# A change to a kernel

A Trainium2 kernel in Tile. Each change is traced through the code before it is run; then its result is given, and at the end why.

## The inputs

From the reference program:

~~~python
D_MODEL = 1024
BATCH = 1
SEQ = 256
DEPTH = 2
CHUNK = 64
EPS = 1e-6
ROPE_BASE = 10000.0
RET_HEADS = 4
RET_DIM = 128
RET_VDIM = 128
ATT_HEADS = 8
ATT_DIM = 64
ATT_LEFT_CHUNKS = 8
REL_CLIP = 128
REL_SIZE = CHUNK - 1 + REL_CLIP + 1
SB_HEADS = 16
SB_DIM = 64
SB_BLOCK = 128
N_EXPERTS = 16
N_GROUPS = 4
TOP_K = 2
D_EXPERT = 512
N_EVEN = (DEPTH + 1) // 2
N_ODD = DEPTH // 2
RET_W = RET_HEADS * RET_DIM
RET_VW = RET_HEADS * RET_VDIM
ATT_W = ATT_HEADS * ATT_DIM
EVEN_IN = 2 * RET_W + 2 * RET_VW + 3 * ATT_W
EVEN_MIX = RET_VW + ATT_W
EVEN_SPLITS = (RET_W, 2 * RET_W, 2 * RET_W + RET_VW, 2 * RET_W + 2 * RET_VW,
               2 * RET_W + 2 * RET_VW + ATT_W, 2 * RET_W + 2 * RET_VW + 2 * ATT_W)
SB_W = SB_HEADS * SB_DIM
ODD_IN = 3 * SB_W
HEAD_DIM = 64
ROPE_DIM = HEAD_DIM // 4
ROPE_THETA = 500000.0
Q_BLOCK = 128
FOX_HEADS = D_MODEL // (2 * HEAD_DIM)
NSA_HEADS = D_MODEL // (2 * HEAD_DIM)
NSA_KV_GROUPS = 2
NSA_HPG = NSA_HEADS // NSA_KV_GROUPS
def setup_inputs(seed=0):
    out = dict(first_inputs(seed))
    for name, value in second_inputs(seed + 1).items():
        if name != "x":
            out[name + "_2"] = value
    return out
def setup_inputs(seed=0):
    import zlib
    import numpy as np
    out = dict(_drawn_inputs(seed))
    spreads = {}
    factors = {'att_q_norm_g': 8.0,
     'att_k_norm_g': 3.837,
     'ev_cmp_pos_k_2': 29.431,
     'ev_cmp_pos_v_2': 4.089,
     'od_lambda_2': 8.0,
     'od_subln_g_2': 64.0,
     'att_rel_bias': 3.241}
    for name, (base, spread) in spreads.items():
        noise = np.random.default_rng([zlib.crc32(name.encode()), seed]).standard_normal(out[name].shape)
        drawn = base * np.exp(spread * noise) if base else spread * noise
        out[name] = __import__('jax').numpy.asarray(drawn.astype(out[name].dtype))
    for name, factor in factors.items():
        out[name] = (out[name] * factor).astype(out[name].dtype)
    return out
~~~

## The kernel

This version passes the check below. Parts that the changes do not touch are left out, as marked.

~~~python
import math
from collections import deque
from contextlib import ExitStack, contextmanager
import numpy as np
import concourse.bass as bass
import concourse.tile as tile
from concourse import mybir
from concourse._compat import with_exitstack
F32 = mybir.dt.float32
F32R = mybir.dt.float32r
BF16 = mybir.dt.bfloat16
I32 = mybir.dt.int32
# ... lines 13 to 17 left out
P = 128
D = 1024
S = 256
# ... lines 21 to 37 left out
_INS = [
    "x", "c", "ada_w", "ada_b", "norm1_g", "norm2_g", "even_w_in", "even_w_out", "att_q_norm_g",
    "att_k_norm_g", "att_rel_bias", "odd_w_in", "odd_w_out", "router_w", "router_b", "exp_w_gate",
    "exp_w_up", "exp_w_down", "mem_2", "positions_2", "sandwich_g_2", "mem_norm_g_2", "ev_w_in_2",
# ... lines 42 to 46 left out
def _pack(parts):
    offs, cols, n = {}, [], 0
    for name, a in parts:
# ... lines 50 to 53 left out
        cols.append(full)
        n += a.shape[1]
    return np.ascontiguousarray(np.concatenate(cols, axis=1)), offs
def shape_constants():
# ... lines 58 to 67 left out
        ("before", np.tile(np.concatenate([np.arange(4)[None, :] > np.arange(4)[:, None],
                                           np.arange(4)[None, :] < np.arange(4)[:, None]], axis=1).reshape(1, 32), (P, 1))),
# ... lines 70 to 72 left out
        ("slots", np.tile(np.arange(1, 257), (P, 1))),
# ... lines 74 to 87 left out
    t = np.arange(S)
# ... lines 89 to 107 left out
class Net:
    def __init__(self, ctx, tc, I, C, ko, fo):
        self.tc, self.nc, self.I, self.C = tc, tc.nc, I, C
# ... lines 111 to 113 left out
        self.gp = en(tc.tile_pool(name="gp", bufs=1))
        self.ring = en(tc.tile_pool(name="ring", bufs=RING))
        self.hl = en(tc.tile_pool(name="hl", bufs=HL))
        self.sp = en(tc.tile_pool(name="sp", bufs=2))
        self.htp = en(tc.tile_pool(name="ht", bufs=1))
        self.turn, self.nload = [self.ring] * RING, 0
        self.ps = en(tc.tile_pool(name="ps", bufs=8, space=PSUM))
# ... lines 121 to 124 left out
        self.stream, self.split_units, self.raws, self.live, self.hold = deque(), deque(), {}, 0, False
# ... lines 126 to 132 left out
    def phase(self, name, ring=0, shared=False):
# ... lines 134 to 151 left out
        t = self.ps.tile([P, 512], dt, tag="bk", name=name)
# ... lines 153 to 163 left out
        ps = self.bank([P, 4, P], name="warm")
# ... lines 165 to 177 left out
    def load(self, src):
        if len(src.shape) == 4:
            raw = self.slot([P, src.shape[2], src.shape[3]])
# ... lines 181 to 183 left out
        return self.fetch(self.slot([P, src.shape[0] // P, src.shape[1]]), src)
    def slot(self, shape):
        pool = self.turn[self.nload % len(self.turn)]
        self.nload += 1
        return pool.tile(shape, F32, tag="hTlo" if pool is self.htp else "w", name="w")
# ... lines 189 to 202 left out
    def plan_rows(self, W, ks=None):
        nk, n = W.shape[0] // P, W.shape[1]
        kr, ku = self.cut_rows(nk, n)
        for k in ks or range(0, nk, ku):
            k1 = k // kr * kr
            self.stream.append((W, (W.tensor.name, W.offset, k1), W[P * k1:P * (k1 + kr), :], (slice(None), slice(k - k1, k - k1 + ku))))
    def plan_cols(self, W):
        for b in range(W.shape[1] // P):
            c0 = 256 * (b // 2)
            self.stream.append((W, (W.tensor.name, W.offset, c0), W[:, c0:c0 + 256],
                                (slice(None), slice(None), slice(128 * (b % 2), 128 * (b % 2) + 128))))
    def plan_out(self, W, order=None, halves=()):
        nk = W.shape[0] // P
        kr = min(nk, 4)
        for k1 in (order or range(0, nk, 2))[::kr // 2]:
            for c in range(2):
                for k0 in range(0, kr, 2):
# ... lines 220 to 222 left out
                    self.stream.append((W, (W.tensor.name, W.offset, k1, c), src,
                                        (slice(None), slice(k0, k0 + 2))))
    def plan_ffn(self, l):
        def raw(w, f):
# ... lines 227 to 231 left out
            self.stream.append((W, (w, l, c0), src, sl))
        for w in ("ffn_wg_2", "ffn_wu_2"):
            for k in (0, 4):
                W = self.I[w][l]
                self.stream.append((W, (w, l, 0), W[:, 0:256], (slice(None), slice(k, k + 4))))
# ... lines 237 to 242 left out
    def plan(self, on):
        I = self.I
# ... lines 245 to 251 left out
        if on("moe0"):
            self.stream.append(None)
# ... lines 254 to 260 left out
        if on("moe1"):
            self.stream.append(None)
# ... lines 263 to 287 left out
    def split_ahead(self, n):
        if self.hold:
            n = 1 if n > AHEAD else self.pre
        while len(self.split_units) < n and self.stream and self.stream[0] is not None \
# ... lines 292 to 295 left out
            self.split_units.append((W, self.wsplit(self.raws[key][sl])))
# ... lines 297 to 333 left out
    def later(self, n, f):
        self.late.append([n, f])
# ... lines 336 to 348 left out
    def along(self, work, rate=1.0):
        self.light.append([work, 0.0, rate])
# ... lines 351 to 380 left out
    def lin_rows(self, hT, W, evac):
# ... lines 382 to 385 left out
        for t in range(2):
            ps = self.bank([P, n], name="lin")
            for k0 in range(0, nk, ku):
                if t == 0:
                    units.append(self.unit(W))
# ... lines 391 to 427 left out
    def hT_tiles(self):
        return (self.htp.tile([P, KD, S], F32R, tag="hThi", name="hThi"),
                self.htp.tile([P, KD, S], F32R, tag="hTlo", name="hTlo"))
# ... lines 431 to 435 left out
        ps = self.bank([P, 4, P], name="tr")
# ... lines 437 to 439 left out
    def norm_cols(self, ps, hT, t, k0, A=None, B=None, both=False):
# ... lines 441 to 511 left out
    def spread(self, ap, rs, scale=1.0):
        ps = self.bank([P, S], name="rsb")
# ... lines 514 to 516 left out
        R = ap.tile([P, S], F32, name="rsb")
        self.nc.scalar.activation(R, ps, AF.Copy, scale=scale)
# ... lines 519 to 529 left out
        ps = self.bank([P, n, P], name="trr")
# ... lines 531 to 542 left out
        nc, I = self.nc, self.I
# ... lines 544 to 567 left out
    def biases(self):
        I = self.I
        v = self.sp.tile([P, P], F32, tag="e2", name="v1")
# ... lines 571 to 575 left out
        ps = self.bank([P, P], name="vt")
        self.tr(ps, v)
        self.nc.vector.tensor_copy(c, ps)
    def vectors(self, ap):
        nc, I = self.nc, self.I
# ... lines 581 to 606 left out
        mk = self.sp.tile([P, 4 * P], F32, tag="e2", name="mk")
# ... lines 608 to 614 left out
    def ada_start(self):
        self.modc, self.moda, self.gate = [], [], {}
        for l in range(2):
            self.modc.append(self.gp.tile([P, 6, 8], F32, name=f"modc{l}"))
            self.moda.append(self.gp.tile([P, 2, 8], F32, name=f"moda{l}"))
# ... lines 620 to 623 left out
    def ada_load(self, n):
        for l, w, half in list(self.ada_todo)[:n]:
            self.ada_raw.extend(self.ada_part(l, w, half, r) for r in range(2))
# ... lines 627 to 630 left out
        nc, I = self.nc, self.I
# ... lines 632 to 684 left out
    def out_start(self, oT, W, ks, parts, order=None):
# ... lines 686 to 728 left out
    def add_gated(self, gate):
        nc = self.nc
        def done(t, ps):
            for c in range(2):
                tmp = self.sp.tile([P, 512], F32, tag="gt" if t else "e2", name="gt2")
# ... lines 734 to 738 left out
    def post_norm(self, ps, t, gbc, rs=None, out=None):
# ... lines 740 to 746 left out
        for c in range(2):
            tmp.append(self.sp.tile([P, 512], F32, tag="e2", name="gt2"))
# ... lines 749 to 767 left out
    def add_mask(self, ps, mask, stop=True):
# ... lines 769 to 772 left out
        ps = [self.bank([P, 384], name="sc") for _ in qk]
# ... lines 774 to 777 left out
    def att_rows(self, ap, ps, more=None, mask=None, scale=1.0, tag=""):
# ... lines 779 to 793 left out
    def p_T(self, ap, p, bufs=2):
        ps = self.bank([P, 384], name="pT")
# ... lines 796 to 806 left out
    def weights_rows(self, ap, ps, more=None, mask=None, gate=None):
# ... lines 808 to 815 left out
    def both(self, o, pT, vs, first=True, last=True):
        for j, (oc, pc) in enumerate(((slice(0, 256), slice(0, 256)), (slice(128, 256), slice(256, 384)))):
            for b in range(2):
                self.nc.tensor.matmul(o[64 * b:64 * b + 64, oc], vs[b][:, j, :], pT[b][:, pc], start=first and j == 0,
                                      stop=last and j == 1, tile_position=(0, 64 * b))
# ... lines 821 to 824 left out
        nc, I = self.nc, self.I
# ... lines 826 to 842 left out
    def mixer0(self):
        nc, I = self.nc, self.I
        W = I["even_w_in"][0]
        fo = self.fo
        with self.phase("m0") as ap:
            oT = ap.tile([P, KD, S], F32R, name="oTh"), ap.tile([P, KD, S], F32R, name="oTl")
# ... lines 849 to 885 left out
            def rotated(dst):
                def evac(t, ps):
                    v = ps.rearrange("p (h two d) -> p h two d", h=4, two=2)
                    t1 = self.sp.tile([P, 4, 2, 64], F32, tag="e1", name="e1")
                    t2 = self.sp.tile([P, 4, 2, 64], F32, tag="e2", name="e2")
# ... lines 891 to 904 left out
            def normed(i, g, scale):
                def evac(t, ps):
# ... lines 907 to 913 left out
                    qn = self.sp.tile([P, 8, 64], F32, tag="e2", name="e2")
                    nc.vector.tensor_tensor(qn, ps.rearrange("p (h d) -> p h d", h=8),
                                            r.unsqueeze(2).to_broadcast([P, 8, 64]), op=ALU.mult)
                    if not att:
                        att["qk"] = self.sp.tile([P, 2, 4, S], F32, tag="xn", name="aqk", bufs=1)
# ... lines 919 to 964 left out
            self.todo.extend([gates, lin(hT, cols(4), normed(0, self.c2[:, 121:122], 0.125)), keys])
# ... lines 966 to 980 left out
            for t in range(2):
# ... lines 982 to 986 left out
                g = self.sp.tile([P, 4, 128], F32, tag="e2", name="e2")
# ... lines 988 to 999 left out
            self.todo.extend([values, self.out_start(oT, I["even_w_out"][0], 6, [(0, 0), (0, 1), (1, 0)])])
# ... lines 1001 to 1017 left out
            def out(j):
                self.need(values)
                o = self.bank([P, S], name="ao")
# ... lines 1021 to 1045 left out
    def moe(self, l):
        nc, I, tc = self.nc, self.I, self.tc
# ... lines 1048 to 1050 left out
        with self.phase(f"moe{l}", MOE_RING, True) as mp:
            self.table("sigmoid_and_others")
            self.pending = None
# ... lines 1054 to 1098 left out
            def rank(val, n, nm):
                c = self.sp.tile([P, n, 4, 8], F32, tag="gt", name=nm + "c")
                own = val.unsqueeze(3).to_broadcast([P, n, 4, 4])
                other = val.unsqueeze(2).to_broadcast([P, n, 4, 4])
                V.tensor_tensor(c[:, :, :, 0:4], other, own, op=ALU.is_gt)
                V.tensor_tensor(c[:, :, :, 4:8], other, own, op=ALU.is_ge)
# ... lines 1105 to 1129 left out
            V.scalar_tensor_tensor(rk, pr, 1.0, pick, op0=ALU.add, op1=ALU.mult)
            pc = self.bank([1, 16], name="pc")
            mm(pc, ones[:, 0:1], pick[:, 0, :], start=True, stop=False)
            mm(pc, ones[:, 0:1], pick[:, 1, :], start=False, stop=True)
            self.warm(WARM[3])
            cnt = mp.tile([1, 8], F32, name="cnt")
            V.tensor_reduce(cnt, pc.rearrange("p (a b) -> p a b", b=2), axis=AX.X, op=ALU.max)
            V.tensor_scalar(cnt[:, 0:FIRST], cnt[:, 0:FIRST], 32.0, None, op0=ALU.add)
            V.tensor_reduce(cnt[:, 0:1], cnt, axis=AX.X, op=ALU.max)
            cnti = mp.tile([1, 8], I32, name="cnti")
            V.tensor_copy(cnti, cnt)
            cs = mp.tile([P, 2, 16], F32, name="cs")
            V.tensor_tensor(cs, sc, pick, op=ALU.mult)
            den = mp.tile([P, 2], F32, name="den")
            V.tensor_reduce(den, cs, axis=AX.X, op=ALU.add)
            V.reciprocal(den, den)
            V.tensor_tensor(cs, cs, den.unsqueeze(2).to_broadcast([P, 2, 16]), op=ALU.mult)
            ch = mp.tile([P, 2, 16], F32R, name="ch")
            cl = mp.tile([P, 2, 16], F32R, name="cl")
            self.split(cs, ch, cl)
            def hot(ps, c0, n):
                m, ohs = 2 * len(ps), []
                io = slots[:, c0:c0 + n].unsqueeze(1).to_broadcast([P, m, n])
                for t in range(2):
                    if m == 4:
                        oh = kept[:, t, :].rearrange("p (e s) -> p e s", e=m)
                    else:
                        oh = mp.tile([P, m, n], F32R, tag=f"oh{m}{t}", name="oh")
                    e = rk[:, t, 2 * ps[0]:2 * ps[0] + m].unsqueeze(2).to_broadcast([P, m, n])
                    V.tensor_tensor(oh, e, io, op=ALU.is_equal)
                    ohs.append(oh.rearrange("p e s -> p (e s)"))
                return ohs
            def gather(oh, hg, k0=0, k1=KD):
                n = hg.shape[2]
                per = min(512 // n, 4)
                for b0 in range(k0, k1, per):
                    ph = self.bank([P, per, n], name="ph")
                    for b in range(per):
                        for i, (t, xx) in enumerate(((0, xh), (0, xl), (1, xh), (1, xl))):
                            pin(mm(ph[:, b, :], xx[:, t, 128 * (b0 + b):128 * (b0 + b) + 128], oh[t],
                                   start=i == 0, stop=i == 3))
                    for b in range(per):
                        k = b0 + b
                        nc.scalar.activation(hg[:, k, :], ph[:, b, :], AF.Identity,
                                             scale=A[:, k:k + 1], bias=B[:, k:k + 1])
            def places(oh, p, r):
                pS = self.bank([P, 256], name="pS")
                pw = self.bank([P, 16], name="pw")
                for t in range(2):
                    self.tr(pS[:, 128 * t:128 * t + 128], oh[t].bitcast(F32))
                    mm(pw, oh[t], ch[:, t, :], start=t == 0, stop=False)
                    mm(pw, oh[t], cl[:, t, :], start=False, stop=t == 1)
                Sm = kept[:, 3 if r else 2, :]
                if not r:
                    ws = mp.tile([P, 1], F32, tag="ws", name="ws", bufs=3)
                else:
                    ws = mp.tile([P, 1], F32, tag="wsa", name="wsa")
                nc.scalar.copy(Sm, pS)
                m = 32 if r else 64
                for i in range(P // m):
                    e = 2 * p + i % 2
                    nc.scalar.copy(ws[m * i:m * i + m, :], pw[m * i:m * i + m, e:e + 1])
                return Sm, ws
            def prepare(p, k1=KD):
                hg = self.sp.tile([P, KD, 256], F32, tag="xn", name="hg", bufs=1)
                self.first = hot((p, p + 1), 0, 64), hg
                gather(*self.first, 0, k1)
            def up(p, W):
                new = p == 0
                if new:
                    prepare(0, 4)
                oh, hg = self.first
                q = slice(128 * (p % 2), 128 * (p % 2) + 128)
                pg = self.bank([P, 512], name="pg")
                pu = self.bank([P, 512], name="pu")
                for w, pp in ((W[0], pg), (W[1], pu)):
                    for k in range(KD):
                        if new and w is W[0] and k == 4:
                            gather(oh, hg, 4, 8)
                        for j in range(2):
# ... lines 1210 to 1217 stand in the diff
                pt = self.bank([P, 4, P], name="hT")
                for k in range(4):
# ... lines 1220 to 1225 stand in the diff
            def scatter(py, t, c, Sm, eh, el):
                mm(py, Sm, eh, start=True, stop=False)
                mm(py, Sm, el, start=False, stop=True)
                xs = self.x[:, t, 512 * c:512 * c + 512]
                V.tensor_tensor(xs, xs, py, op=ALU.add)
            def down(W, hidT, Sm, ws, last=False):
                eo = self.htp.tile([P, 4, 512], F32R, tag="hThi", name="eo")
                po = [self.bank([P, 512], name="po") for c in range(2)]
                for k0 in (0, 2):
                    for c in range(2):
                        for k in range(k0, k0 + 2):
                            for j in range(2):
                                pin(mm(po[c][64 * j:64 * j + 64, :], hidT[:, k, 64 * j:64 * j + 64],
                                       W[2][j][k // 2][:, k % 2, 512 * c:512 * c + 512], start=k == 0, stop=k == 3,
# ... lines 1240 to 1246 stand in the diff
                    cs = slice(512 * c, 512 * c + 512)
                    of = self.sp.tile([P, 512], F32, tag="gt", name="of")
                    V.scalar_tensor_tensor(of, po[c], ws, gate[:, cs], op0=ALU.mult, op1=ALU.mult)
                    if last and c:
                        back(1)
                    nc.scalar.copy(eh[c], of)
                    lo = V.tensor_tensor(el[c], of, eh[c].bitcast(F32), op=ALU.subtract)
                    if last:
                        pin(lo)
                    if last and c == 0:
                        self.table("natural_log_exp_and_others")
                self.pending = back
                if last:
                    back(3)
                    if l:
                        self.split_ahead(PRE)
            def more_up(p, r, W, hidT):
                oh = hot((p,), 32 + 32 * r, 32)
                hg = self.sp.tile([P, KD, 64], F32, tag="e1", name="hga")
                gather(oh, hg)
                pp = self.bank([P, 512], name="pgu")
                for gu in ((0, 1),) if W else ((0,), (1,)):
                    w = W[:2] if W else [weights(src, 512, p, self.spare) if c in gu else None
                                         for c, src in enumerate(("exp_w_gate", "exp_w_up"))]
                    for k in range(KD):
                        for c in gu:
                            for j in range(2):
                                i = 2 * c + j
                                mm(pp[32 * i:32 * i + 32, :], hg[:, k, 32 * j:32 * j + 32], w[c][j][k // 4][:, k % 4, :],
                                   start=k == 0, stop=k == KD - 1, tile_position=(0, 32 * i))
                twice = self.sp.tile([P, 2, 2, 64], F32R, tag="gt", name="ohd")
                for t in range(2):
                    V.tensor_copy(twice[:, t], oh[t].unsqueeze(1).to_broadcast([P, 2, 64]))
                Sm, ws = places([twice[:, t].rearrange("p c s -> p (c s)") for t in range(2)], p, r)
                hd = self.sp.tile([P, 512], F32, tag="gt", name="hda")
                nc.scalar.copy(hd, pp)
                pt = self.bank([P, 4, P], name="hT")
                for k in range(4):
                    self.tr(pt[:, k, :], hd[:, 128 * k:128 * k + 128])
                nc.scalar.activation(hidT, pt[:, :, 0:64], AF.Silu)
                V.tensor_tensor(hidT, hidT, pt[:, :, 64:128], op=ALU.mult)
                return Sm, ws
            def more_down(p, W, hidT, Sm, ws):
                po = self.bank([P, 512], name="po")
                w = W[2] if W else weights("exp_w_down", 256, p, self.spare)
                for k in range(4):
                    for i in range(4):
                        j, c = i % 2, i // 2
                        mm(po[32 * i:32 * i + 32, :], hidT[:, k, 32 * j:32 * j + 32],
                           w[j][k // 2][:, k % 2, 512 * c:512 * c + 512], start=k == 0, stop=k == 3,
                           tile_position=(0, 32 * i))
                of = self.sp.tile([P, 512], F32, tag="gt", name="of")
                for c in range(2):
                    h = slice(64 * c, 64 * c + 64)
                    V.scalar_tensor_tensor(of[h, :], po[h, :], ws[h, :], gate[h, 512 * c:512 * c + 512], op0=ALU.mult,
                                           op1=ALU.mult)
                eh, el = (self.sp.tile([P, 512], F32R, tag="e1", name="eoa") for i in range(2))
                self.split(of, eh, el)
                for c in range(2):
                    h = slice(64 * c, 64 * c + 64)
                    for t in range(2):
                        scatter(self.bank([P, 512], name="py"), t, c, Sm[h, 128 * t:128 * t + 128], eh[h, :], el[h, :])
# ... lines 1309 to 1315 stand in the diff
            engines = (mybir.EngineType.PE, mybir.EngineType.DVE, mybir.EngineType.Activation)
            def weights(src, step, p, into=None):
                w = I[src][l, 2 * p], I[src][l, 2 * p + 1]
                n = w[0].shape[1]
                into = [t.rearrange("p (k n) -> p k n", n=n) for t in into or [self.slot([P, 2048]) for i in range(4)]]
# ... lines 1321 to 1334 stand in the diff
                if p < FIRST:
                    down(W, *up(p, W))
                    continue
                count = nc.values_load(cnti[0:1, p:p + 1], min_val=0, max_val=S, engines=engines)
                hidT = self.sp.tile([P, 4, 64], F32, tag="e2", name="hidTb")
                with tc.If(count > 64):
                    Sm, ws = more_up(p, 1, W, hidT)
# ... lines 1342 to 1347 stand in the diff
        W = I["odd_w_in"][0]
        V, Sc = nc.vector, nc.scalar
        mm = nc.tensor.matmul
        with self.phase("m1", 1) as ap:
            oT = ap.tile([P, KD, S], F32R, name="oTh"), ap.tile([P, KD, S], F32R, name="oTl")
            hT = self.norm_T(self.x, *self.scale_shift(1, 0))
            part = {}
            nuinc = ap.tile([P, P], F32R, name="nuinc")
            nones = ap.tile([P, P], F32R, name="nones")
            def dense(g):
                qkv = self.room()[:, 0:1536].rearrange("p (i b s) -> p i b s", i=3, b=2)
                part[g] = qT, kT, v = [qkv[:, i] for i in range(3)]
                yield from self.lin_rows(hT, W[:, 2048 + 256 * g:2304 + 256 * g], lambda t, ps: self.copy(v[:, t, :], ps))
                yield from self.lin_cols(hT, W[:, 256 * g:256 * g + 256],
                                         lambda b, ps: Sc.activation(qT[:, b, :], ps, AF.Copy, scale=0.125))
                yield from self.lin_cols(hT, W[:, 1024 + 256 * g:1280 + 256 * g], lambda b, ps: self.copy(kT[:, b, :], ps))
            st = {}
            us = self.sp.tile([P, 5, 384], F32R, tag="xn", name="us", bufs=1)
            def scores(j):
                if j % 2 == 0:
                    self.drain()
                    if j < 6:
                        self.todo.append(dense(j // 2 + 1))
                    else:
                        self.todo.append(self.out_start(oT, I["odd_w_out"][0], 6, [(0, 0), (0, 1), (1, 0)]))
                qT, kT, _ = part[j // 2]
                m = j % 2
                zz = [self.bank([P, 384], name="z") for _ in range(2)]
                for os, ks, qs in ((slice(0, 256), slice(0, 128), slice(0, 256)),
                                   (slice(256, 384), slice(128, 256), slice(128, 256))):
                    for b, z in zip((0, 64), zz):
                        pin(mm(z[:, os], kT[b:b + 64, m, ks], qT[b:b + 64, m, qs], start=os.start == 0, stop=False))
                st[j] = []
                for b, z in enumerate(zz):
                    self.add_mask(z, "stick")
                    u = self.sp.tile([P, 384], F32, tag="e1", name="u")
                    V.tensor_scalar(u, z, 60.0, None, op0=ALU.min)
                    Sc.activation(u, u, AF.Exp)
                    Sc.activation(u, u, AF.Ln, bias=1.0)
                    V.tensor_tensor(u, u, z, op=ALU.max)
                    uh = ap.tile([P, 384], F32R, tag="uh", name="uh", bufs=4)
                    ul = us[:, (2 * j + b) % 5, :]
                    self.split(u, uh, ul)
                    st[j].append((z, uh, ul))
            def sums(j):
                for b, (z, *uu) in enumerate(st[j]):
                    for u in uu:
                        mm(z[:, 0:256], nuinc, u[:, 0:256], start=False, stop=False, skip_group_check=True)
                        mm(z[:, 128:256], nones, u[:, 256:384], start=False, stop=False, skip_group_check=True)
                        mm(z[:, 256:384], nuinc, u[:, 256:384], start=False, stop=u is uu[1], skip_group_check=True)
                    a = ap.tile([P, 384], F32, tag="a", name="a", bufs=2)
                    Sc.activation(a, z, AF.Exp)
                    st[j][b] = a
            def out(j):
                o, v = self.bank([P, 256], name="so"), part[j // 2][2]
                for os, t, as_ in ((slice(0, 256), 0, slice(0, 256)), (slice(128, 256), 1, slice(256, 384))):
                    for b, a in enumerate(st[j]):
                        vs = slice(128 * (j % 2) + 64 * b, 128 * (j % 2) + 64 * b + 64)
                        mm(o[64 * b:64 * b + 64, os], v[:, t, vs], a[:, as_], start=t == 0, stop=t == 1,
                           tile_position=(0, 64 * b))
                self.finish(oT, o, j)
                self.ready = j + 1
            pin = self.tc.keep_in_program_order
            first = self.sp.tile([P, 2, P], F32, tag="e2", name="sums")
            pin(nc.gpsimd.dma_start(first, self.C["sums"][:, P:].rearrange("p (i q) -> p i q", i=2)))
            self.run(dense(0))
            self.flush()
            self.along(self.ada(8, True), ADA1)
            pin(V.tensor_copy(nones, first[:, 0, :]))
            pin(V.tensor_copy(nuinc, first[:, 1, :]))
            for i in range(10):
                for lag, step in ((0, scores), (2, out), (1, sums)):
                    if 0 <= i - lag < 8:
                        step(i - lag)
                        self.fill(2.2)
            self.drain()
            self.settle()
            self.router(1)
            self.out_end(self.add_gated(self.gate[1, 2]), False)
    def rope_setup(self):
        nc = self.nc
        V = nc.vector
        with self.tc.tile_pool(name="rp", bufs=1) as rp:
# ... lines 1431 to 1445 left out
            for nm, ph in (("cos2", 0.25), ("sin2", 0.0)):
# ... lines 1447 to 1459 left out
                self.trig.append(o)
    def rope_rows(self, view, t, nh):
# ... lines 1462 to 1464 left out
        a = self.sp.tile([P, 4, nh, 8], F32, tag="e2", name="rope")
# ... lines 1466 to 1471 left out
    def mixer2(self):
        nc, I = self.nc, self.I
        V, Sc, G = nc.vector, nc.scalar, nc.gpsimd
        mm = nc.tensor.matmul
        W = I["ev_w_in_2"][0]
        with self.phase("m2") as ap:
# ... lines 1478 to 1486 left out
            nqT = ap.tile([P, 4, S], F32, name="nqT")
            kT2 = ap.tile([P, 2, S], F32, name="kT2")
# ... lines 1489 to 1492 left out
            fall = ap.tile([72, S], F32R, name="fall")
# ... lines 1494 to 1504 left out
            def dense(g):
                c0 = 256 * g
                if not fx:
                    fx["qk"] = self.sp.tile([P, 2, 4, S], F32, tag="xn", name="fqk", bufs=1)
# ... lines 1509 to 1544 left out
            def forget():
# ... lines 1546 to 1555 left out
                pg = self.bank([72, S], name="fall")
# ... lines 1557 to 1562 left out
            def compressed():
# ... lines 1564 to 1594 left out
                for nm in "kv":
# ... lines 1596 to 1601 left out
                    part.append(self.sp.tile([P, P], F32, tag="e2", name="cpart"))
# ... lines 1603 to 1624 left out
                rep = self.sp.tile([P, 2, 4, 16], F32, tag="e2", name="rep")
# ... lines 1626 to 1652 left out
                pt = self.bank([P, S], name="csT")
# ... lines 1654 to 1669 left out
            def nout(i):
                m, br = i // 2, i % 2
                if br == 0:
                    cz["o"] = self.bank([P, S], name="no")
# ... lines 1674 to 1699 left out
            def out(j):
                o = self.bank([P, S], name="fo")
# ... lines 1702 to 1711 left out
            oT = ap.tile([P, KD, S], F32R, name="oTh"), ap.tile([P, KD, S], F32R, name="oTl")
            self.ready = 0
            self.todo.extend([first, second,
# ... lines 1715 to 1720 left out
    def mixer3(self):
        nc, I = self.nc, self.I
        V, Sc, G = nc.vector, nc.scalar, nc.gpsimd
        mm = nc.tensor.matmul
        W = I["od_w_in_2"][0]
        lam_init = 0.8 - 0.6 * math.exp(-0.3 * 1)
        with self.phase("m3") as ap:
# ... lines 1728 to 1744 left out
            def dense(g):
                qT = ap.tile([P, 2, S], F32, tag="qT", name="qT", bufs=2)
                kT = ap.tile([P, 2, S], F32, tag="kT", name="kT", bufs=2)
# ... lines 1748 to 1765 left out
            def scores(h):
                if h % 2 == 0:
                    self.drain()
                    if h < 6:
                        self.todo.append(dense(h // 2 + 1))
                    else:
                        self.todo.append(self.out_start(oT, I["od_w_out_2"][0], 6, [(0, 0), (0, 1), (1, 0)]))
# ... lines 1773 to 1776 left out
                for br in range(2):
# ... lines 1778 to 1781 left out
                    st[h].append((p, sm))
# ... lines 1783 to 1789 left out
            def out(h):
# ... lines 1791 to 1800 left out
                def turn():
                    ps = self.bank([P, S], name="trr")
# ... lines 1803 to 1811 left out
            oT = ap.tile([P, KD, S], F32R, name="oTh"), ap.tile([P, KD, S], F32R, name="oTl")
# ... lines 1813 to 1834 left out
    def cross(self, l):
        nc, I = self.nc, self.I
        V, Sc = nc.vector, nc.scalar
        mm = nc.tensor.matmul
        with self.phase(f"ca{l}") as ap:
            kT, v = self.kv[:, 0], self.kv[:, 1]
            qT = ap.tile([P, 2, S], F32, name="qT")
            keys = self.memory_keys(l)
            hT, fs = self.norm_raw(ap, self.sand(l, 2),
                               (ap.tile([P, KD, S], F32R, name="hTh"), ap.tile([P, KD, S], F32R, name="hTl")),
                                   lambda t, hT: (next(keys), next(keys)))
            self.run(keys)
            oT = ap.tile([P, 2, S], F32R, name="oTh"), ap.tile([P, 2, S], F32R, name="oTl")
# ... lines 1848 to 1857 left out
            self.todo.extend([values, self.out_start(oT, I["ca_wo_2"][l], 0, [])])
# ... lines 1859 to 1900 left out
    def ffn(self, l, out=None):
        nc, I = self.nc, self.I
        V, Sc = nc.vector, nc.scalar
        mm = nc.tensor.matmul
        with self.phase(f"ff{l}", 2) as ap:
# ... lines 1906 to 1908 left out
            def rows(t, hT):
                units.extend(self.unit(W) for W in (wg, wg, wu, wu) if t == 0)
                pairs.append(self.bank([P, 2, 256], name="pr"))
# ... lines 1912 to 1926 left out
            fh = ap.tile([P, 2, S], F32R, name="fh")
            fl = ap.tile([P, 2, S], F32R, name="fl")
# ... lines 1929 to 1940 left out
            def up(f):
# ... lines 1942 to 1948 left out
                if not rsb:
                    rsb.append(self.spread(ap, rs))
# ... lines 1951 to 1957 left out
            def down(f, t, cc=(0, 1)):
                if t == 0:
                    act[f] += self.unit(wd)
                gh, gl, wh, wl = act[f]
                ts = slice(128 * t, 128 * t + 128)
                for c in cc:
                    cs = slice(512 * c, 512 * c + 512)
                    self.mm3(y[t][c], (gh[:, ts], gl[:, ts]), (wh[:, 0, cs], wl[:, 0, cs]), f == 0, f == nf - 1,
                             f >= late)
                if t and 1 in cc:
                    self.free()
            late = nf - 4
            for f in range(2, nf + 1):
# ... lines 1971 to 1976 left out
                if f == nf:
                    down(late, 1)
                for d in ((0, 1) if f == 2 else (f - 1,)):
                    down(d, 0)
                    if d < late:
                        down(d, 1)
            self.post_norm(y[0], 0, gbc, (rs, rsd), out)
            self.hold = True
            for c in range(2):
                for f in range(late + 1, nf):
                    down(f, 1, (c,))
            self.post_norm(y[1], 1, gbc, (rs, rsd), out)
@with_exitstack
def tile_net(ctx, tc, I, C, ko, fo, out, stages=None):
    nc = tc.nc
    net = Net(ctx, tc, I, C, ko, fo)
    on = lambda s: stages is None or s in stages
# ... lines 1994 to 2044 left out
    arrays, I = {}, {}
# ... lines 2046 to 2048 left out
        I[name] = nc.dram_tensor(f"in_{name}", a.shape, mybir.dt.from_np(a.dtype), kind="ExternalInput").ap()
# ... lines 2050 to 2059 left out
~~~

## The check

Each version is built for the chip and then run in the instruction-level simulator with its race detector on. The run must end, and the outputs must be finite and agree with the reference within bounds. A version can fail by a data race, a semaphore race, a deadlock, NaN or inf, wrong values, a read of memory that it has not written, or a refusal by the build. The simulator fills memory that was never written with NaN and refuses most reads of bytes that still belong to an earlier tile. Tile gives a tile its slot at its first write; tiles of one tag take their slots in the order in which the code first writes them, while other ready work may be reordered; a deadlock over slots is found when the kernel is built.

## Change 1, to the kernel above

~~~diff
--- before.py
+++ after.py
@@ -1210,8 +1210,7 @@
                             pin(mm(pp[64 * j:64 * j + 64, :], hg[:, k, q][:, 64 * j:64 * j + 64], w[j][k // 4][:, k % 4, :],
                                    start=k == 0, stop=k == KD - 1, tile_position=(0, 64 * j)))
                 if self.pending:
-                    self.pending()
-                Sm, ws = places([oh[t][:, q] for t in range(2)], p, 0)
+                    self.pending(2)
                 hd = self.sp.tile([P, 512], F32, tag="e1", name="hd")
                 nc.scalar.activation(hd, pg, AF.Silu)
                 V.tensor_tensor(hd, hd, pu, op=ALU.mult)
@@ -1220,6 +1219,9 @@
                     self.tr(pt[:, k, :], hd[:, 128 * k:128 * k + 128])
                 hidT = self.sp.tile([P, 4, P], F32, tag="e2", name="hidT")
                 V.tensor_copy(hidT, pt)
+                if self.pending:
+                    self.pending(2)
+                Sm, ws = places([oh[t][:, q] for t in range(2)], p, 0)
                 if p in (1, 3, 5):
                     prepare(p + 1)
                 return hidT, Sm, ws
@@ -1240,7 +1242,7 @@
                                        tile_position=(0, 64 * j)))
                 eh, el = [eo[:, c, :] for c in range(2)], [eo[:, 2 + c, :] for c in range(2)]
                 order = [(c, t) for c in range(2) for t in range(2)]
-                def back(n=4):
+                def back(n):
                     for c, t in [order.pop(0) for i in range(n)]:
                         scatter(self.bank([P, 512], name="py"), t, c, Sm[:, 128 * t:128 * t + 128], eh[c], el[c])
                 for c in range(2):
@@ -1309,7 +1311,6 @@
             def rounds(r):
                 with tc.If(left > 32 + 32 * r):
                     for rr, pp in [(1, e) for e in range(FIRST if r == 2 else 0)] + [(r, e) for e in range(8)]:
-                        hidT = self.sp.tile([P, 4, 64], F32, tag="e2", name="hidTa")
                         more_down(pp, None, hidT, *more_up(pp, rr, None, hidT))
                     if r < 6:
                         rounds(r + 1)
@@ -1321,14 +1322,20 @@
                 cut = [(j, k0) for k0 in range(0, w[0].shape[0], step) for j in range(2)]
                 t = [self.fetch(raw, w[j][k0:k0 + step, :]) for raw, (j, k0) in zip(into, cut)]
                 return t[0::2], t[1::2]
+            def first_two(p):
+                return [weights("exp_w_gate", 512, p), weights("exp_w_up", 512, p)]
+            def rest():
+                nonlocal left
+                W.extend(first_two(6))
+                self.spare = [self.slot([P, 2048]) for i in range(4)]
+                left = nc.values_load(cnti[0:1, 0:1], min_val=0, max_val=2 * S, engines=engines + (mybir.EngineType.SP,))
+                rounds(2)
+            left, W = None, []
             for p in range(8):
-                W = [weights("exp_w_gate", 512, p), weights("exp_w_up", 512, p)]
-                self.spare = [self.slot([P, 2048]) for i in range(4)]
-                if p == 7:
-                    left = nc.values_load(cnti[0:1, 0:1], min_val=0, max_val=2 * S,
-                                          engines=engines + (mybir.EngineType.SP,))
-                    rounds(2)
-                W.append(weights("exp_w_down", 256, p, self.spare))
+                if p != 6:
+                    W = first_two(p)
+                    self.spare = None
+                W = W[-2:] + [weights("exp_w_down", 256, p, self.spare)]
                 if p == 7:
                     self.turn, self.nload = [self.ring] * RING, 0
                     self.resume()
@@ -1342,6 +1349,8 @@
                 own = up(p, W)
                 with tc.If(count > 64):
                     more_down(p, W, hidT, Sm, ws)
+                if p == 5:
+                    rest()
                 down(W, *own, p == 7)
     def mixer1(self):
         nc, I = self.nc, self.I
~~~

### Trace

1. The diff, hunk by hunk.
- Hunk 1 (`up`): `self.pending()` becomes `self.pending(2)`; the `places` call leaves this spot. Touches `order`, PSUM tag `bk` (`py`, `pS`, `pw`), `kept[:, 2, :]`, tag `ws`.
- Hunk 2 (`up`): a second `self.pending(2)` and the `places` call now follow `V.tensor_copy(hidT, pt)`.
- Hunk 3 (`back`): the default `n=4` goes.
- Hunk 4 (`rounds`): the allocation `hidT = self.sp.tile([P, 4, 64], F32, tag="e2", name="hidTa")` is removed; the name `hidT` stays in the next line.
- Hunk 5: new `first_two` and `rest`; `rounds(2)` leaves `p == 7`; `self.spare` is None except at p = 6; `W` is rebuilt. Touches tag `w` slots, `left`, `cnti`.
- Hunk 6: `rest()` is called at p = 5, before `down`.

2. Do the pops from `order` add up? Each `down` builds four entries.
- p = 0: `self.pending` is None, so both calls are skipped.
- p = 1 to 7: `up(p)` pops 2 + 2 from the `order` of `down(p-1)`, which empties it.
- `down(7)` has `last` true: `back(1)` at c = 1 pops (0,0), and `back(3)` pops the rest.
The count is 4 on every trip. The printed callers all pass an argument.

3. Is `Sm` overwritten before the scatters of the previous pair read it? `Sm = kept[:, 2, :]` for r = 0 is written by `nc.scalar.copy(Sm, pS)` in `places`. The second `self.pending(2)` stands directly above `Sm, ws = places(...)`, so all four scatters of p-1 are traced as readers before that write. `places` also reads `oh`, which is `kept[:, t, :]` for m = 4; `prepare(p + 1)` rewrites it, but only after `places`. In `rest()`, `places` runs with r of 1 or more and writes `kept[:, 3, :]`, and `hot((p,), ...)` has m = 2 and uses `oh2t` tiles. So `kept[:, 0:3]` survives `rest()`. The down of pair 4 has been fully scattered in `up(5)` by then.

4. Does `W` hold the right weights?
- p = 5: `W = first_two(5)`, then `W = W[-2:] + [down5]` gives [g5, u5, d5].
- `rest()` extends that list in place to [g5, u5, d5, g6, u6]; `down(W, *own)` reads `W[2]`, still d5.
- p = 6: `W[-2:]` is [g6, u6], and d6 goes into the `self.spare` made in `rest()`.
- p = 7: a fresh `first_two(7)`, with `into` None, so new slots.
The indices agree. `nonlocal left` binds, since `left, W = None, []` assigns it in `moe`. During `rounds`, d5, g6, u6 and the spare four are all live: 16 slots of [P, 2048], against 12 before. `MOE_RING` and the make-up of `self.turn` are left out, so the fit cannot be checked.

5. Which tile does `rounds` now name as `hidT`? Without the local assignment, the name resolves to the variable of `moe` itself. The `hidT` in `up` is local to `up`. The only assignment in the scope of `moe` is `hidT = self.sp.tile([P, 4, 64], F32, tag="e2", name="hidTb")` in the loop. It is reached for p ≥ `FIRST`. `rest()` stands after the `continue`, so it runs only when `FIRST` ≤ 5, and then the name is the `hidTb` of p = 5. The value of `FIRST` is left out. There is no unbound name.

6. Does reuse of that one tile give wrong data? In each round `more_up` writes all of it with `nc.scalar.activation(hidT, pt[:, :, 0:64], AF.Silu)` before `more_down` reads it. Successive pairs write and read in turn on one tile, with tracked dependencies. The earlier use by `more_down(p, W, hidT, Sm, ws)` precedes `rest()`. Values hold.

7. Do the slots of tag `e2` suffice? `self.sp` has `bufs=2`. At p = 5 the order is:
- `hidTb5`, written in `with tc.If(count > 64)`: slot one.
- the `hidT` of `up(5)`, written by `V.tensor_copy(hidT, pt)`: slot two, live until the matmuls of `down(5)`.
- `rest()`, then `down(5)`.
Had the removed line stayed, each `hidTa` would be allocated inside the `If` while slot two is held until after it. With the line removed, `rounds` needs no new `e2` slot, and the live count stays 2. `hidTb5` is released after `rounds`, and `hidTb6` takes its slot afterwards. The suspicion of an `e2` deadlock closes on that removal.

8. Tag `xn`, `bufs=1`. `prepare(6)` at the end of `up(5)` writes a new `hg`, live across `rest()` until `up(7)`. `more_up` uses `hga` under tag `e1`, not `xn`. Whether `self.spare` or other slots alias another live tile depends on `self.turn`.

9. That alias needs a closer look. `slot` reads `tag="hTlo" if pool is self.htp else "w"`, so one turn may be the single `hTlo` slot of `htp` (`bufs=1`). The call order of `slot` per pair was g, u, spare (used for d): 12 calls. It is now g, u, d, and for pair 6 g, u, spare-as-d: the same 12 calls in the same sequence. Each tile therefore lands in the same pool as before; only lifetimes overlap differently. g6 and u6 wait on tiles a full turn earlier. With a turn of 16 or more, the spare of pair 6 follows u5 or older tiles, all released after `more_down(5)` at the latest. With fewer than 16, a spare would wait on d5, which `down(5)` reads after the `If` that writes the spare, and the build would find a cycle. The printed lines do not give the length.

10. Tags `e1`, `gt`, `wsa`, `ws` across `rounds`.
- `e1`: `hd` of `up(5)` is dead after its transposes; `eh`, `el` take two slots inside `more_down`.
- `gt`: no tile is held from outside.
- `wsa`: the tile of p = 5 is last read in `more_down`, before `rest()`.
- `ws` of pair 5 has `bufs=3` and `rounds` does not allocate it.
- `eo` under `hThi`: that of pair 4 is finished, that of pair 5 is not yet written.

11. PSUM, 8 banks. In `up`: `pg`, `pu`, two `py`, `pt`, two `py`, `pS`, `pw`. Each is evacuated without depending on a later bank. `pg` and `pu` are freed before the second pair of `py`. No bank stays live across `rest()`, as `po` is allocated in `down`.

12. Results. `rounds` adds into `self.x` through `scatter`; moving it earlier changes only the order of fp32 additions. The gathers read `xh` and `xl`, not `self.x`. `cnti` is written once, before the loop. d6 is fetched into the spare after `rounds`, behind its readers in trace order.

13. Weighing. No printed line shows a fault that is certain. The riskiest new access is the write of the outer `hidTb` inside the nested `If` blocks of `rounds`; the loop's `hidT = self.sp.tile(..., name="hidTb")` at p = 5 binds it, and the full `Silu` write precedes each read. The open risk is a slot deadlock on tag `w` with 16 tiles live, which rests on the unprinted ring length. The forecast is a pass.

Verdict before the run: it passes the check (chance of passing: 66 in 100).

### Result

The version passed the check. It also gave the right result on a Trainium2 chip.

## Why change 1 passed

A near version deadlocked:

~~~text
DeadlockException: Deadlock detected!
Tile w_10432 (needed by I-10433, InstDMACopy from kernel.py::190) is waiting for a slot of tag 'w' (without tag= or offset=, a tile's tag is its name) of pool 'ring' (bufs=5); all of that tag's slots are held by w_3707, w_3712, w_3713, w_3714, w_3715.
Tile ph_3744 (needed by I-3737, BassTileConditionalBlock from kernel.py::1314) is waiting for a slot of tag 'bk' of pool 'ps' (bufs=8); only 2 of that tag's slots are held (by po_3686, po_3687), but this control-flow block can't start until as many are free as its body uses.
[cut]
~~~

From that version to this one (the hunks that bear on the fault; 4 others are left out):

~~~diff
--- before.py
+++ after.py
@@ -1223,4 +1222,5 @@
                 if self.pending:
                     self.pending(2)
+                Sm, ws = places([oh[t][:, q] for t in range(2)], p, 0)
                 if p in (1, 3, 5):
                     prepare(p + 1)
@@ -1231,5 +1231,5 @@
                 xs = self.x[:, t, 512 * c:512 * c + 512]
                 V.tensor_tensor(xs, xs, py, op=ALU.add)
-            def down(W, hidT, Sm, ws, last=False, between=None):
+            def down(W, hidT, Sm, ws, last=False):
                 eo = self.htp.tile([P, 4, 512], F32R, tag="hThi", name="eo")
                 po = [self.bank([P, 512], name="po") for c in range(2)]
@@ -1241,6 +1241,4 @@
                                        W[2][j][k // 2][:, k % 2, 512 * c:512 * c + 512], start=k == 0, stop=k == 3,
                                        tile_position=(0, 64 * j)))
-                if between:
-                    between()
                 eh, el = [eo[:, c, :] for c in range(2)], [eo[:, 2 + c, :] for c in range(2)]
                 order = [(c, t) for c in range(2) for t in range(2)]
@@ -1353,5 +1350,7 @@
                 with tc.If(count > 64):
                     more_down(p, W, hidT, Sm, ws)
-                down(W, *own, p == 7, rest if p == 6 else None)
+                if p == 5:
+                    rest()
+                down(W, *own, p == 7)
     def mixer1(self):
         nc, I = self.nc, self.I
~~~

The weak place is the call of `rounds(2)` inside `rest()`. The message states the rule: a control-flow block "can't start until as many are free as its body uses", here slots of tag `bk` (bufs=8).

The near version ran `rest` through `between()` inside `down`, after the matmuls into `po` and before `V.scalar_tensor_tensor(of, po[c], ...)` reads them. `po_3686` and `po_3687` held 2 banks, leaving 6, and their readers stood behind the block. The block for `ph_3744` could not start, and the banks could not be freed. The wait of `w_10432` on pool `ring` (bufs=5) is likely a consequence; the message is cut and does not say.

This version places `if p == 5:` / `rest()` above `down(W, *own, p == 7)`. `po` is allocated in `down`, the `order` of pair 4 is emptied by the two `self.pending(2)` calls in `up`, `pS` and `pw` are copied out in `places`, and the `ph` banks of `prepare(6)` are read out in `gather`. All 8 banks can be freed before the block. The original kernel was safe the same way: `rounds(2)` stood ahead of `up` and `down` of pair 7.

Moving `rest()` alone, without the other differences, was not run. The near version's deadlock arose in the build, so no program reached a chip.

The trace in hindsight. Step 11 decided it: "No bank stays live across `rest()`, as `po` is allocated in `down`", exactly where the near version deadlocked. Step 13 ranked tag `w` and `hidTb` above it, and the trace never stated the rule that a conditional block needs the new slots of its body free at the start.

One clause of step 1 is false as written: `self.spare` is not None outside p = 6 too, since `rest()` sets it during p = 5 and `rounds` uses it there; step 4 has this right. Step 11's list of banks in `up` omits the `ph` banks of `gather`, which are read out before `rest()`, so its conclusion stands. 

Steps 4, 8 and 9 rested on left-out lines (`MOE_RING`, `self.turn`), step 5 on the value of `FIRST`. The pass settles that the 16 live weight tiles fit (4 each for d5, g6, u6 and the spare) and that `hidT` is bound in `rounds`. Step 7's case with `hidTa` kept was not run alone.

To carry over. When a change moves a `tc.If` block, list the tiles of each tag its body allocates that are written before the block and still read or written after it. The block starts only when as many slots are free as its body needs new, beyond those that its tiles already hold, so PSUM banks held across it can deadlock the build.
